# A change to a kernel

A Trainium2 kernel in raw Bass. Each change is traced through the code before it is run; then its result is given, and at the end why.

## The inputs

From the reference program:

~~~python
D_MODEL = 1024
BATCH = 1
SEQ = 1024
DEPTH = 1
CONV_DIM = D_MODEL
CONV_KERNEL = 31
POOL_DIM = D_MODEL
POOL_WINDOWS = (2, 4, 8, 16)
N_POOL_GROUPS = len(POOL_WINDOWS)
POOL_GROUP_DIM = POOL_DIM // N_POOL_GROUPS
POOL_OUT_GROUP_DIM = D_MODEL // N_POOL_GROUPS
D_FF = 2816
FFN_KERNEL = 3
IN_COLS = 2 * CONV_DIM + POOL_DIM + 2 * D_MODEL
EPS = 1e-6
kernel_name = "hybrid_gated_conformer_pool_block"
_drawn_inputs = setup_inputs
def setup_inputs(seed: int = 0) -> dict:
    key = jax.random.key(seed)
    ks = jax.random.split(key, 20)
    f32 = jnp.float32
    nrm = lambda k, shape: jax.random.normal(k, shape, f32)
    L, D = DEPTH, D_MODEL
    return {
        "x": nrm(ks[0], (BATCH, SEQ, D)),
        "w_in": nrm(ks[1], (L, D, IN_COLS)) * D ** -0.5,
        "b_in": nrm(ks[2], (L, IN_COLS)) * 0.02,
        "conv_dw_w": nrm(ks[3], (L, CONV_KERNEL, CONV_DIM)) * CONV_KERNEL ** -0.5,
        "conv_dw_b": nrm(ks[4], (L, CONV_DIM)) * 0.02,
        "conv_ln_g": 1.0 + 0.05 * nrm(ks[5], (L, CONV_DIM)),
        "conv_ln_b": 0.02 * nrm(ks[6], (L, CONV_DIM)),
        "conv_w_out": nrm(ks[7], (L, CONV_DIM, D)) * CONV_DIM ** -0.5,
        "pool_w": nrm(ks[8], (L, N_POOL_GROUPS, POOL_GROUP_DIM, POOL_OUT_GROUP_DIM)) * POOL_GROUP_DIM ** -0.5,
        "pool_scale": 1.0 + 0.05 * nrm(ks[9], (L, D)),
        "mix_w_out": nrm(ks[10], (L, D, D)) * D ** -0.5,
        "norm_mix": 1.0 + 0.05 * nrm(ks[11], (L, D)),
        "ffn_w_up": nrm(ks[12], (L, D, 2 * D_FF)) * D ** -0.5,
        "ffn_dw_w": nrm(ks[13], (L, FFN_KERNEL, 2 * D_FF)) * FFN_KERNEL ** -0.5,
        "ffn_dw_b": nrm(ks[14], (L, 2 * D_FF)) * 0.02,
        "ffn_w_down": nrm(ks[15], (L, D_FF, D)) * D_FF ** -0.5,
        "norm_ffn": 1.0 + 0.05 * nrm(ks[16], (L, D)),
        "norm_final": 1.0 + 0.05 * nrm(ks[17], (D,)),
    }
def setup_inputs(seed=0):
    import zlib
    import numpy as np
    out = dict(_drawn_inputs(seed))
    spreads = {}
    factors = {'b_in': 6.445,
     'conv_dw_b': 4.413,
     'conv_ln_g': 2.858,
     'conv_ln_b': 8.0,
     'ffn_dw_b': 4.066,
     'pool_scale': 3.492,
     'norm_ffn': 2.711}
    for name, (base, spread) in spreads.items():
        noise = np.random.default_rng([zlib.crc32(name.encode()), seed]).standard_normal(out[name].shape)
        drawn = base * np.exp(spread * noise) if base else spread * noise
        out[name] = __import__('jax').numpy.asarray(drawn.astype(out[name].dtype))
    for name, factor in factors.items():
        out[name] = (out[name] * factor).astype(out[name].dtype)
    return out
~~~

## The kernel

This version passes the check below. Parts that the changes do not touch are left out, as marked.

~~~python
EPS = 1e-6
P = 128
SEQ = 1024
HALF = SEQ // 2
PARTS = 4
PART = SEQ // PARTS
DM = 1024
KT = DM // P
TAPS = 31
PHASE = (TAPS + 1) // 2
PAD = PHASE - 1
WINDOWS = (2, 4, 8, 16)
NG = len(WINDOWS)
WPAD = max(WINDOWS)
D_FF = 2816
FT = D_FF // P
CH = 8 * P
# ... lines 18 to 76 left out
def build(nc, x, xT, wstream, wffn, pool_w, params, outT):
# ... lines 78 to 84 left out
    FIRST = ((0, PART), (PART, HALF), (HALF, SEQ))
    NF = len(FIRST)
# ... lines 87 to 89 left out
    with ctx:
# ... lines 91 to 96 left out
        def sem(name):
            return ctx.enter_context(nc.semaphore(name))
        def sems(*names):
            return [sem(n) for n in names]
        TS = KT * SEQ
        h_hi, h_lo = sb("h_hi", TS, f32r), sb("h_lo", TS, f32r)
        res = sb("res", TS)
        cv, cv_r = two_views("cv", "cv_r", TS)
# ... lines 105 to 107 left out
        GLW = 2 * (PAD + HALF)
        tmp = sb("tmp", 2 * GLW + 2 * SEQ + WPAD)
# ... lines 110 to 115 left out
        ps = ctx.enter_context(nc.psum_tensor("ps", [P, 4 * SEQ], f32))
        def slot(n, a=0, b=SEQ):
            return ps[:, n * SEQ + a:n * SEQ + b]
        def bank(n, a=0, b=HALF):
            return ps[:, n * HALF + a:n * HALF + b]
        def tile(t, i, a=0, b=SEQ):
            return t[:, bass.ds(i * SEQ + a, b - a)]
        def span(h):
            return h * HALF, (h + 1) * HALF
        def part(p):
            return p * PART, (p + 1) * PART
        def par1(name, i):
            return par[:, bass.ds(i + _cols[name], 1)]
        csum = tmp[:, 2 * GLW:2 * GLW + SEQ]
        sgb = tmp[:, 2 * GLW + SEQ:2 * GLW + 2 * SEQ]
        def apart(t):
            return t.rearrange("p (m t) -> p t m", t=2)
        def planes(t):
            return t.rearrange("p (t m) -> p t m", t=2)
        def together(t):
            return t.rearrange("p (t m) -> p m t", t=2)
        def glu(c, odd, delay=0):
            return tmp[:, bass.ds((c % 2) * GLW + odd * (PAD + HALF) + PAD - delay, HALF)]
        def glu_planes(c):
            return planes(tmp[:, bass.ds((c % 2) * GLW, GLW)])[:, :, PAD:]
        def glu_both(c, delay=0):
            return cv[:, bass.ds(c * SEQ + PAD - delay, HALF)]
        sq = [tmp[:, i * GLW:i * GLW + SEQ] for i in range(2)]
# ... lines 144 to 148 left out
        raw_ffn = [tmp[:, 0:BLOCK], res[:, 0:BLOCK]]
        raw_down = [tmp[:, 0:BLOCK], raw[:, 0:BLOCK]]
        w_sum = [tmp[:, 3 * SEQ + 64 + i * HALF:3 * SEQ + 64 + (i + 1) * HALF] for i in range(2)]
        acc_a = [raw[:, 0:SEQ], tile(res, 2), tile(res, 4)]
        acc_b = [raw[:, SEQ:2 * SEQ], tile(res, 3), tile(res, 5)]
        v1 = [res[:, 6 * SEQ + i * HALF:6 * SEQ + (i + 1) * HALF] for i in range(2)]
        u2, u3 = (res[:, 7 * SEQ + i * HALF:7 * SEQ + (i + 1) * HALF] for i in range(2))
        g_in = [tmp[:, (2 + i) * SEQ:(3 + i) * SEQ] for i in range(2)]
# ... lines 157 to 160 left out
        def moving(h_t, m_t, name, k):
# ... lines 162 to 165 left out
            return tile(h_t, 4 * row + k, *span(col))
# ... lines 167 to 182 left out
            if name[0] == "T":
                at = (int(name[1]) - 1) * BLOCK + k * HALF
                return m_t[:, at:at + SEQ].rearrange("p (k n) -> p k n", k=2)
            row, col = int(name[1]) - 1, int(name[2]) - 1
            at = (4 * row + k) * SEQ
            return h_t[:, at:at + 2 * SEQ].rearrange("p (k n) -> p k n", k=2)[:, :, col * HALF:(col + 1) * HALF]
# ... lines 189 to 194 stand in the diff
                return w_hi[:, n * CH:(n + 1) * CH], w_lo[:, n * CH:(n + 1) * CH]
            a = (n - 2) * 2 * CH
            return ga_r[:, a:a + CH], ga_r[:, a + CH:a + 2 * CH]
        nf_total = tmp[:, 2 * SEQ:3 * SEQ]
        nf_sq = [tmp[:, 3 * SEQ + i * HALF:3 * SEQ + (i + 1) * HALF] for i in range(2)]
        nf_scale = tmp[:, SEQ:SEQ + PART]
        XW = WPAD + SEQ
        px = [cv[:, 6 * SEQ:6 * SEQ + XW], ga[:, 6 * SEQ:6 * SEQ + XW]]
        pst = [tmp[:, 2 * GLW + SEQ:2 * GLW + SEQ + XW], res[:, 6 * SEQ:6 * SEQ + XW]]
        pw_raw = res[:, 4 * SEQ:6 * SEQ]
        pp_hi = [ga_r[:, i * SEQ:(i + 1) * SEQ] for i in range(2)]
        pp_lo = [ga_r[:, (2 + i) * SEQ:(3 + i) * SEQ] for i in range(2)]
        GW = 4 * P
        pw_hi = [ga_r[:, (4 + i) * SEQ:(4 + i) * SEQ + GW] for i in range(2)]
        pw_lo = [ga_r[:, (4 + i) * SEQ + GW:(4 + i) * SEQ + 2 * GW] for i in range(2)]
# ... lines 210 to 216 stand in the diff
        inverted = sem("inverted")
        s1_half, s1_out, pool_mm = sems("s1_half", "s1_out", "pool_mm")
        var_done, std_done, bc_done = sems("var_done", "std_done", "bc_done")
        def norm(i, names):
            return {"nth": i + 1} | {n: sem(f"norm{i}_{n}") for n in names}
        n1 = [norm(p, ("val", "hi", "lo_v", "lo_p")) for p in range(NF)]
        pos_sum, third_half, val_half, first_glu = sems("pos_sum", "third_half", "val_half", "first_glu")
        pads, sums, pw_hi_done, pw_lo_done, p_mean, p_hi, p_lo = sems(
            "pads", "sums", "pw_hi_done", "pw_lo_done", "p_mean", "p_hi", "p_lo")
        gated = sem("gated")
        val_out, glu_done, conv_tap, conv_last, cv_done, cs_done, gb_done = sems(
            "val_out", "glu_done", "conv_tap", "conv_last", "cv_done", "cs_done", "gb_done")
        ln = norm(NF, ("mean", "d", "sq", "sum", "n", "z"))
        h_used, z_hi, z_lo = sems("h_used", "z_hi", "z_lo")
        co_a, co_m, co_hi, co_lo = sems("co_a", "co_m", "co_hi", "co_lo")
        x1_done = sem("x1_done")
        n2_sq, n2_sum = sems("n2_sq", "n2_sum")
        n2 = [norm(NF + 1 + h, ("val", "hi", "lo_v", "lo_p")) for h in range(2)]
        x1_loaded = sem("x1_kept_most")
        x1_back = [sem(f"x1_back{i}") for i in range(2)]
        x1_last = sem("x1_kept_last")
        t_sum, t_hi, t_lo = sems("t_sum", "t_hi", "t_lo")
        f_raw = [sem(f"f_raw{i}") for i in range(2)]
# ... lines 240 to 243 left out
        g_kept = [sem(f"g_kept{i}") for i in range(3)]
        g_back = [sem(f"g_back{i}") for i in range(2)]
# ... lines 246 to 248 left out
        nf = [norm(NF + 3 + h, ("sq", "sum", "out")) for h in range(len(FINAL))]
# ... lines 250 to 252 left out
        def wait(eng, s, v):
            if not (isinstance(v, int) and v <= 0):
                eng.wait_ge(s, v)
# ... lines 256 to 258 left out
        def _(sp):
            x_s, x_d = res[:, :].rearrange("p (k n) -> p k n", k=KT), xT.rearrange("(k p) n -> p k n", p=P)
            x_p = x.rearrange("(k p) n -> p k n", p=P)
            def load_positions(k0, k1):
                sp.dma_start(x_pos[:, k0 * SEQ:k1 * SEQ].rearrange("p (k n) -> p k n", k=k1 - k0),
                             x_p[:, k0:k1, :]).then_inc(pos_loaded[k0], 16)
            def load_x(p, k0, k1):
                a, b = FIRST[p]
                sp.dma_start(x_s[:, k0:k1, a:b], x_d[:, k0:k1, a:b]).then_inc(x_loaded[p][k0], 16)
            def load_weights(n):
                s = n % 2
                sp.dma_start(raw[:, s * CH:(s + 1) * CH], wstream[n * P:(n + 1) * P, :]).then_inc(raw_loaded[s], 16)
            load_positions(0, 1)
            load_positions(1, 2)
            load_weights(0)
# ... lines 274 to 289 stand in the diff
                    sp.dma_start(raw[:, s * CH:(s + 1) * CH],
                                 wstream[bass.ds((2 * i + s) * P, P), :]).then_inc(raw_loaded[s], 16)
            o_d = outT.rearrange("(k p) n -> p k n", p=P)
            def ffn_weights(b, dst, n):
                sp.wait_ge(f_wlo, n)
# ... lines 295 to 354 left out
        def _(pool):
# ... lines 356 to 362 left out
            def split(n, s, i):
                pool.wait_ge(raw_loaded[s], 16 * (i + 1))
                wait(pool, w_used, n - 3 if isinstance(n, int) and n < N_FIRST + 2 else n - 1)
                pool.sem_inc(split_go, 1)
                r, hi, lo = (t[:, s * CH:(s + 1) * CH] for t in (raw, w_hi, w_lo))
                pool.tensor_scalar(hi, r, 1.0, 0.0, ALU.mult, ALU.add).then_inc(w_hi_done, 1)
                pool.wait_ge(w_hi_done, n + 1)
# ... lines 370 to 376 stand in the diff
                    pool.memset(cv[:, i * SEQ:i * SEQ + PAD], 0.0).then_inc(glu_done, 1)
                    pool.tensor_tensor(glu_both(i), glu(i, 0), glu(i, 1), ALU.add).then_inc(glu_done, 1)
                if what == "cs":
                    pool.wait_ge(cv_done, i + 1)
                    wait(pool, cs_done, i)
                    pool.tensor_tensor(csum, csum, tile(cv, i), ALU.add).then_inc(cs_done, 1)
                if what == "gb":
                    pool.wait_ge(s1_out, out_of(TURN["b", i]))
                    pool.tensor_tensor(tile(res, i), sgb, tile(res, i), ALU.mult).then_inc(gb_done, 1)
                if what == "lo":
                    wait(pool, pool_mm, 2 * i)
# ... lines 388 to 390 left out
                if what == "w":
                    pool.wait_ge(pw_loaded, 16)
                    wait(pool, pool_mm, 2 * (i - 1))
                    r = pw_raw[:, i * GW:(i + 1) * GW]
                    pool.tensor_scalar(pw_hi[i % 2], r, 1.0, 0.0, ALU.mult, ALU.add).then_inc(pw_hi_done, 1)
# ... lines 396 to 398 left out
            def split_first(n):
                pool.wait_ge(raw_loaded[n % 2], 16 * (n // 2 + 1))
                r, (hi, lo) = raw[:, n % 2 * CH:(n % 2 + 1) * CH], first_w(n)
                pool.tensor_scalar(hi, r, 1.0, 0.0, ALU.mult, ALU.add).then_inc(w_hi_done, 1)
                pool.wait_ge(w_hi_done, n + 1)
                pool.tensor_tensor(lo, r, hi.bitcast(f32), ALU.subtract).then_inc(w_split, 1)
            def low_halves(z, a, b, bufs, ks=range(1, KT, 2)):
                for k in ks:
                    pool.wait_ge(z["hi"], k + 1)
                    val = bufs[k % 4] if bufs else tile(res, k, a, b)
                    pool.tensor_tensor(tile(h_lo, k, a, b), val, tile(h_hi, k, a, b).bitcast(f32),
# ... lines 410 to 417 stand in the diff
                for x in BESIDE.get(n, ()):
                    beside(x[:-1], int(x[-1]))
            def splits(i0, i1):
                with pool.Fori(i0, i1) as i:
                    for s in range(2):
# ... lines 423 to 425 left out
            for n in range(FIRST_LOW, N_FFN):
                split(n, n % 2, n // 2)
                low_halves(n2[0], *span(0), None, (2 * (n - FIRST_LOW) + 1,))
            for n in range(N_FFN, N_FFN + 2):
                split(n, n % 2, n // 2)
            for n in range(N_FFN + 2, NCHUNKS):
# ... lines 432 to 434 left out
                hi, lo = up_kept(cv_r, s), up_kept(ga_r, s)
                pool.tensor_scalar(hi, raw[:, s * CH:(s + 1) * CH], 1.0, 0.0, ALU.mult, ALU.add).then_inc(w_hi_done, 1)
                pool.wait_ge(w_hi_done, n + 1)
                pool.tensor_tensor(lo, raw[:, s * CH:(s + 1) * CH], hi.bitcast(f32), ALU.subtract).then_inc(w_split, 1)
            low_halves(n2[1], *span(1), None)
            def w_low(n, src):
                pool.wait_ge(f_whi, n + 1)
                hi = ring_part(w_hi, h_hi, cv_r, ring_slot(n))
                lo = ring_part(w_lo, h_lo, ga_r, ring_slot(n))
                pool.tensor_tensor(lo, src, hi.bitcast(f32), ALU.subtract).then_inc(f_wlo, 1)
            def quarter(t, i):
                return t[:, i * HALF:(i + 1) * HALF]
            for p in range(PLAIN, FT):
# ... lines 448 to 455 left out
                pool.tensor_tensor(w_sum[0], w21, w22, ALU.add).then_inc(f_sum, 1)
                pool.wait_ge(f_sum, done + 1)
                pool.tensor_tensor(w_sum[1], w_sum[0], w11, ALU.add).then_inc(f_sum, 1)
                pool.tensor_tensor(w21, w11, w21, ALU.add).then_inc(f_sum, 1)
# ... lines 460 to 467 left out
                pool.tensor_tensor(w12, w_sum[1], w12, ALU.add).then_inc(f_sum, 1)
# ... lines 469 to 477 left out
            last = [tile(res, k, *FINAL[2]) for k in range(KT - BY_POOL, KT)]
            for j in range(BY_POOL):
                pool.tensor_scalar(last[j], last[j], par1("norm_final", KT - BY_POOL + j), None, ALU.mult).then_inc(last_gain, 1)
            pool.wait_ge(last_scale, 1)
            for j in range(BY_POOL):
                pool.wait_ge(last_gain, j + 1)
                pool.tensor_tensor(last[j], last[j], nf_scale, ALU.mult).then_inc(last_out, 1)
        @block.scalar
        def _(act):
            def deviation(z, std, var, n=HALF // P):
                act.wait_ge(var_done, z["nth"] - NF)
                act.activation(small[:, std:std + n], var[:, 0:n], ACT.Sqrt, bias=eps[:, :]).then_inc(std_done, 1)
# ... lines 490 to 496 stand in the diff
                (a, b), std = FIRST[p], POS_STD[p]
                act.wait_ge(pos_sum, b // P)
                act.activation(small[:, std:std + (b - a) // P], small[:, POS_SUMS + a // P:POS_SUMS + b // P], ACT.Sqrt,
# ... lines 500 to 506 stand in the diff
            square_sum(0)
            square_sum(1)
# ... lines 509 to 548 stand in the diff
            def read_out(turn, second, second_val, out_ap, func, **kw):
                for h in range(2):
                    act.wait_ge(*((s1_half, turn + 1) if h == 0 else (second, second_val)))
                    hold(turn)
                    act.activation(out_ap[:, h * HALF:(h + 1) * HALF], slot(1, *span(h)), func, **kw).then_inc(s1_out, 1)
            def value(c, n):
                act.wait_ge(w_used, n + 1)
                wait(act, cv_done, c - 1)
                act.activation(glu_planes(c), apart(slot(0)), ACT.Identity, bias=par1("b_in", c)).then_inc(val_out, 1)
            def gate(c, turn, n):
                if c == 6:
                    act.wait_ge(p_lo, 2 * NG)
                for h in range(2):
                    act.wait_ge(*((s1_half, turn + 1) if h == 0 else (w_used, n + 1)))
                    act.activation(planes(tile(cv, c))[:, :, h * PART:(h + 1) * PART], apart(slot(1, *span(h))),
                                   ACT.Sigmoid, bias=par1("b_in", KT + c)).then_inc(s1_out, 1)
            def gate_a(c, turn, n):
                read_out(turn, w_used, n + 1, tile(ga, c), ACT.Sigmoid, bias=par1("b_in", 3 * KT + c))
            def gate_b(c, turn, n):
                wait(act, gb_done, c)
                if isinstance(c, int) and c == 0:
                    act.wait_ge(p_mean, 2 * NG)
                read_out(turn, w_used, n + 1, sgb, ACT.Sigmoid, bias=par1("b_in", 4 * KT + c))
            def pool_in(t, turn, n):
                wait(act, p_lo, 2 * (t // 2))
                read_out(turn, w_used, n + 1, px[t % 2][:, WPAD:], ACT.Identity, bias=par1("b_in", 2 * KT + t))
            def pool_hi(g):
                for j in range(2):
                    act.wait_ge(p_mean, 2 * g + j + 1)
                    wait(act, pool_mm, 2 * g)
                    act.activation(pp_hi[j], px[j][:, WPAD:], ACT.Copy).then_inc(p_hi, 1)
            def pool_out(g, turn):
                for m in range(2):
                    read_out(turn + m, pool_mm, 2 * g + m + 1, tile(res, 2 * g + m), ACT.Copy, scale=par1("scale", 2 * g + m))
# ... lines 583 to 598 left out
            def ln_squares(c0, c1):
                for c in range(c0, c1):
                    act.wait_ge(ln["d"], c + 1)
                    wait(act, ln["sum"], c - 1)
                    act.activation(sq[c % 2], tile(cv, c), ACT.Square).then_inc(ln["sq"], 1)
# ... lines 604 to 607 left out
            deviation(ln, 16, slot(3), KT)
            def ln_silu(c0, c1):
                for c in range(c0, c1):
                    act.wait_ge(ln["n"], c + 1)
                    act.activation(tile(cv, c), tile(cv, c), ACT.Silu, bias=par1("ln_b", c), scale=par1("ln_g", c)).then_inc(ln["z"], 1)
# ... lines 613 to 618 left out
            act.activation(tile(ga, KT - 1), slot(0), ACT.Sigmoid, bias=par1("b_in", 4 * KT - 1)).then_inc(s1_out, 2)
            for c in range(KT):
                act.wait_ge(*((h_used, c + 1) if c < KT - 1 else (w_used, N_OUT)))
                act.wait_ge(ln["z"], c + 1)
                act.activation(tile(h_hi, c), together(tile(cv, c)), ACT.Copy).then_inc(z_hi, 1)
            act.wait_ge(gb_done, KT - 1)
            act.activation(sgb, slot(1), ACT.Sigmoid, bias=par1("b_in", 5 * KT - 1)).then_inc(s1_out, 2)
            act.wait_ge(z_lo, KT)
            xr = xT.rearrange("(k p) n -> p k n", p=P)
            with act.Fori(0, KT // 2) as i:
                for j in range(2):
                    act.wait_ge(co_m, 2 * i + j + 1)
                    act.activation(tile(cv_r, 2 * i + j), tile(res, 2 * i + j), ACT.Copy).then_inc(co_hi, 1)
                act.wait_ge(co_lo, 2 * i + 2)
                act.dma_start(res[:, bass.ds(2 * i * SEQ, 2 * SEQ)].rearrange("p (k n) -> p k n", k=2),
# ... lines 634 to 637 left out
            def x1_square(t):
# ... lines 639 to 641 left out
                wait(act, n2_sum, t - 1)
                act.activation(sq2(t), half, ACT.Square).then_inc(n2_sq, 1)
                act.dma_start(kept[:, m, h * HALF:(h + 1) * HALF], half).then_inc(x1_last if h else x1_loaded, 16)
            def norm2_high(h, k):
                act.wait_ge(n2[h]["val"], k + 1)
                act.activation(tile(h_hi, k, *span(h)), tile(res, k, *span(h)), ACT.Copy).then_inc(n2[h]["hi"], 1)
# ... lines 648 to 657 left out
            def t_high(name, n_sum, src):
# ... lines 659 to 662 left out
                act.activation(four(cv_r, 2 * at), src, ACT.Copy).then_inc(t_hi, 1)
            def first_a(p, need):
# ... lines 665 to 667 left out
                act.activation(acc_a[p % 3], slot(2 * (p % 2)), ACT.Identity, bias=par1("ffn_b", p),
                               scale=par1("ffn_w", p * 3 + 2)).then_inc(f_acca, 1)
            def first_b(p, need):
# ... lines 671 to 673 left out
                act.activation(acc_b[p % 3], slot(2 * (p % 2) + 1), ACT.Identity, bias=par1("ffn_b", p + FT),
                               scale=par1("ffn_w", (p + FT) * 3 + 2)).then_inc(f_accb, 1)
# ... lines 676 to 678 left out
            def w_high(n, src):
# ... lines 680 to 685 left out
                act.activation(ring_part(w_hi, h_hi, cv_r, ring_slot(n)), src, ACT.Copy).then_inc(f_whi, 1)
# ... lines 687 to 699 left out
            def gated_high(f):
# ... lines 701 to 705 left out
                act.activation(g_tile(h_hi, cv_r, f), g_in[f % 2].rearrange("p (k n) -> p k n", k=2), ACT.Copy).then_inc(g_hi, 1)
            for h in range(2):
                act.wait_ge(n2[h]["lo_v"], KT // 2)
# ... lines 709 to 712 left out
            t_high("T1", 1, four(res, 0, 0))
# ... lines 714 to 716 left out
            t_high("T3", 2, four(res, 0, 1))
            for j in range(2):
                pair_high(PLAIN, j)
            t_high("T4", 4, four(res, 4, 0))
            pair_high(PLAIN, 2)
            act.wait_ge(t_lo, 4)
            for p in range(PLAIN, FT):
# ... lines 724 to 739 left out
                act.activation(v1[p % 2], slot(2 * (p % 2), 0, HALF), ACT.Copy).then_inc(f_v1, 1)
# ... lines 741 to 772 left out
            for m in range(4):
                act.wait_ge(dn_ev, KT + m + 1)
                wait(act, half_sum, m - 1)
                act.activation(nf_total if m == 0 else tmp[:, 3 * SEQ:4 * SEQ], tile(res, m), ACT.Square).then_inc(half_sq, 1)
            act.wait_ge(half_sum, 3)
            for f in range(len(FINAL)):
                n = FINAL[f][1] - FINAL[f][0]
                for m in range(4):
# ... lines 781 to 784 left out
                    act.activation(nf_sq[t % 2][:, 0:n], tile(res, 4 + m, *FINAL[f]), ACT.Square).then_inc(nf[f]["sq"], 1)
                    if f and m == 0:
                        deviation(nf[f - 1], 8 * (f - 1), bank(6, 4 * (f - 1)), (4, 2)[f - 1])
            deviation(nf[2], 16, bank(6, 8), 2)
            act.wait_ge(bc_done, nf[2]["nth"] + 1)
            act.activation(nf_scale, bank(1, 0, PART), ACT.Copy).then_inc(last_scale, 1)
        @block.vector
        def _(dve):
            def invert(z, std, n=HALF // P):
                dve.wait_ge(std_done, z["nth"])
                dve.reciprocal(small[:, std + n:std + 2 * n], small[:, std:std + n]).then_inc(inverted, 1)
            def normed(p, shared):
                z, (a, b) = n1[p], FIRST[p]
# ... lines 798 to 811 stand in the diff
                low(KT - 1)
            def settled(z, shared):
                dve.wait_ge(z["lo_v"], KT // 2 if shared else KT)
                if shared:
                    dve.wait_ge(z["lo_p"], KT // 2)
            dve.wait_ge(consts, 5)
            for c in range(2):
                for odd in range(2):
                    a = c * GLW + odd * (PAD + HALF)
                    dve.memset(tmp[:, a:a + PAD], 0.0).then_inc(pads, 1)
            dve.memset(csum, 0.0).then_inc(pads, 1)
# ... lines 823 to 828 stand in the diff
            for t in px + pst:
                dve.memset(t[:, 0:WPAD], 0.0).then_inc(pads, 1)
            taps_w = par[:, _cols["conv_w"]:_cols["conv_w"] + KT * TAPS].rearrange("p (c t) -> p c t", c=KT)
            both = both_w[:, :].rearrange("p (c t) -> p c t", c=KT)
# ... lines 833 to 849 stand in the diff
                acc_b, acc_e, acc_o = bank(4), bank(5), bank(6)
                n = 0
                for u in range(PHASE):
                    if u == at:
                        between()
                    back = PHASE - 1 - u
                    sums = [(acc_b, glu_both(c, back), both_w[:, bass.ds(c * PHASE + u, 1)]),
                            (acc_e, glu(c, 0, back), par1("conv_w", c * TAPS + 2 * u))]
                    if back:
                        sums.append((acc_o, glu(c, 1, back - 1), par1("conv_w", c * TAPS + 2 * u + 1)))
                    for acc, x, w in sums:
                        if u == 0:
                            dve.tensor_scalar(acc, x, w, None, ALU.mult).then_inc(conv_tap, 1)
                        else:
                            dve.wait_ge(conv_tap, base + n - 2)
                            out = x if acc is acc_o and back == 1 else acc
                            dve.scalar_tensor_tensor(out=out, in0=x, scalar=w, in1=acc, op0=ALU.mult,
                                                     op1=ALU.add).then_inc(conv_tap, 1)
                        n += 1
                even, odd = (cv[:, bass.ds(c * SEQ + i * HALF, HALF)] for i in range(2))
                bias = par1("conv_b", c)
                dve.wait_ge(conv_tap, base + n)
                dve.tensor_tensor(odd, acc_b, glu(c, 1), ALU.subtract).then_inc(conv_last, 1)
                dve.scalar_tensor_tensor(out=even, in0=glu(c, 1, 1), scalar=bias, in1=acc_e, op0=ALU.add,
                                         op1=ALU.add).then_inc(conv_last, 1)
                dve.wait_ge(conv_last, 2 * c + 2)
                dve.scalar_tensor_tensor(out=odd, in0=odd, scalar=bias, in1=acc_e, op0=ALU.add,
# ... lines 877 to 882 left out
            def pool_mean(g):
                w = WINDOWS[g]
                for j in range(2):
                    dve.wait_ge(s1_out, out_of(TURN["p", 2 * g + j]))
                    src, d, n = px[j], 1, 0
                    while d < w:
                        added(dve.tensor_tensor(pst[n][:, WPAD:], src[:, WPAD:], src[:, WPAD - d:WPAD - d + SEQ], ALU.add))
                        src, d, n = pst[n], 2 * d, 1 - n
                    e = _cols["edge"] + g * WPAD
                    added(dve.tensor_tensor(src[:, WPAD:2 * WPAD], src[:, WPAD:2 * WPAD], par[:, e:e + WPAD], ALU.mult))
                    dve.scalar_tensor_tensor(out=px[j][:, WPAD:], in0=src[:, WPAD:], scalar=1.0 / w, in1=px[j][:, WPAD:],
                                             op0=ALU.mult, op1=ALU.subtract).then_inc(p_mean, 1)
# ... lines 895 to 904 left out
            dve.tensor_tensor(csum, csum, tile(cv, KT - 1), ALU.add).then_inc(cs_done, 1)
            dve.wait_ge(ln["mean"], 2)
            def centre(c):
                dve.tensor_tensor(tile(cv, c), tile(cv, c), slot(2), ALU.subtract).then_inc(ln["d"], 1)
            def add_square(squared, summed, k):
                dve.wait_ge(squared, k + 1)
                wait(dve, summed, k)
                if k == 0:
                    dve.tensor_copy(csum, sq[0]).then_inc(summed, 1)
                else:
                    dve.tensor_tensor(csum, csum, sq[k % 2], ALU.add).then_inc(summed, 1)
# ... lines 916 to 922 left out
            for c in range(KT):
                dve.tensor_tensor(tile(cv, c), tile(cv, c), slot(2), ALU.mult).then_inc(ln["n"], 1)
            for c in range(KT):
                dve.wait_ge(z_hi, c + 1)
                dve.tensor_tensor(tile(h_lo, c), together(tile(cv, c)), tile(h_hi, c).bitcast(f32), ALU.subtract).then_inc(z_lo, 1)
            dve.wait_ge(s1_out, out_of(TURN["a", KT - 1]))
            dve.wait_ge(gb_done, KT)
            with dve.Fori(0, KT // 2) as i:
                for j in range(2):
                    m = 2 * i + j
                    dve.wait_ge(w_used, N_OUT + m + 1)
                    dve.tensor_tensor(tile(ga, m), slot(j), tile(ga, m), ALU.mult).then_inc(co_a, 1)
                    dve.wait_ge(co_a, m + 1)
                    dve.tensor_tensor(tile(res, m), tile(ga, m), tile(res, m), ALU.add).then_inc(co_m, 1)
                    dve.wait_ge(co_hi, m + 1)
                    dve.tensor_tensor(tile(ga_r, m), tile(res, m), tile(cv_r, m).bitcast(f32), ALU.subtract).then_inc(co_lo, 1)
            dve.wait_ge(xre_loaded, 16 * (KT // 2))
            def x1_add(t):
# ... lines 941 to 943 left out
                dve.tensor_tensor(half, bank(t % 4), half, ALU.add).then_inc(x1_done, 1)
            def add_square2(t):
# ... lines 946 to 950 left out
                else:
                    dve.wait_ge(n2_sum, t)
                    dve.tensor_tensor(csum[:, a:b], csum[:, a:b], sq2(t), ALU.add).then_inc(n2_sum, 1)
            def norm2(h, k):
# ... lines 955 to 958 left out
                dve.scalar_tensor_tensor(out=half, in0=half, scalar=par1("norm_ffn", k), in1=slot(2, *span(h)),
                                         op0=ALU.mult, op1=ALU.mult).then_inc(z["val"], 1)
                if k % 2:
                    dve.wait_ge(z["hi"], k)
                    dve.tensor_tensor(tile(h_lo, k - 1, *span(h)), tile(res, k - 1, *span(h)),
                                      tile(h_hi, k - 1, *span(h)).bitcast(f32), ALU.subtract).then_inc(z["lo_v"], 1)
# ... lines 965 to 986 left out
            dve.tensor_tensor(b22, b11, b22, ALU.add).then_inc(t_sum, 1)
# ... lines 988 to 993 left out
            def taps(p, f, acc, started, first_tap, done, s):
                dve.wait_ge(started, p + 1)
                for d, s_done in ((1, first_tap), (2, done)):
                    dve.scalar_tensor_tensor(out=acc[:, d:], in0=slot(s, 0, SEQ - d), scalar=par1("ffn_w", f * 3 + 2 - d),
                                             in1=acc[:, d:], op0=ALU.mult, op1=ALU.add).then_inc(s_done, 1)
# ... lines 999 to 1005 left out
            def gate(p):
                dve.wait_ge(f_gelu, p + 1)
                dve.wait_ge(f_cb, p + 1)
                dve.tensor_tensor(acc_b[p % 3], acc_a[p % 3], acc_b[p % 3], ALU.mult).then_inc(f_g, 1)
            def gated_low(f):
                dve.wait_ge(g_hi, f + 1)
                dve.tensor_tensor(g_tile(h_lo, ga_r, f), g_in[f % 2].rearrange("p (k n) -> p k n", k=2),
                                  g_tile(h_hi, cv_r, f).bitcast(f32), ALU.subtract).then_inc(g_lo, 1)
# ... lines 1014 to 1020 left out
            for p in range(PLAIN, FT):
# ... lines 1022 to 1056 left out
                dve.tensor_tensor(pc, u2, pc, ALU.add).then_inc(f_post, 1)
# ... lines 1058 to 1064 left out
            def evict(n):
# ... lines 1066 to 1070 left out
                dve.tensor_tensor(tile(res, m), slot(m % 4), tile(res, m), ALU.add).then_inc(dn_ev, 1)
# ... lines 1072 to 1081 left out
            for m in range(4):
                dve.wait_ge(half_sq, m + 1)
                if m:
                    wait(dve, half_sum, m - 1)
                    dve.tensor_tensor(nf_total, nf_total, tmp[:, 3 * SEQ:4 * SEQ], ALU.add).then_inc(half_sum, 1)
            def last_add(f, m):
# ... lines 1088 to 1091 left out
                dve.tensor_tensor(x, bank(t % 6, 0, FINAL[f][1] - FINAL[f][0]), x, ALU.add).then_inc(x2_done, 1)
            def last_square(f, m):
# ... lines 1094 to 1096 left out
                dve.tensor_tensor(nf_total[:, a:b], nf_total[:, a:b], nf_sq[(4 * f + m) % 2][:, 0:b - a], ALU.add).then_inc(nf[f]["sum"], 1)
            def final(f, k):
                if k == 0:
                    dve.wait_ge(bc_done, nf[f]["nth"])
                t = tile(res, k, *FINAL[f])
                dve.scalar_tensor_tensor(out=t, in0=t, scalar=par1("norm_final", k),
                                         in1=bank((7, 7, 0)[f], 0, FINAL[f][1] - FINAL[f][0]),
                                         op0=ALU.mult, op1=ALU.mult).then_inc(nf[f]["out"], 1)
# ... lines 1105 to 1117 left out
        def _(pe):
# ... lines 1119 to 1122 left out
            def half_tile(s, out, h, mov_hi, mov_lo, ready=None):
                for k in range(KT):
# ... lines 1125 to 1127 left out
                    last = three(out, w_hi[:, c:c + P], w_lo[:, c:c + P],
                                 tile(mov_hi, k, *span(h)), tile(mov_lo, k, *span(h)), k == 0, k == KT - 1)
                return last
            def project(n, s, dst, mov_hi, mov_lo, ready=None, half_sem=None):
                pe.wait_ge(w_split, n + 1)
                for h in range(2):
                    last = half_tile(s, slot(dst, *span(h)), h, mov_hi, mov_lo, ready)
                    if h or half_sem:
                        last.then_inc(w_used if h else half_sem, 1)
            def pair_part(n, dst, a, b, ready, used=None, half_sem=None, between={}):
# ... lines 1138 to 1140 left out
                for k, j in blocks:
# ... lines 1142 to 1148 left out
                    last = three(slot(dst + j, a, b), w_hi[:, c:c + P], w_lo[:, c:c + P],
                                 tile(h_hi, k, a, b), tile(h_lo, k, a, b), k == 0, k == KT - 1)
# ... lines 1151 to 1172 left out
            def low_of(z, shared):
                if not shared:
                    return lambda k: (z["lo_v"], k + 1)
                return lambda k: (z["lo_p"] if k % 2 else z["lo_v"], k // 2 + 1)
            pe.wait_ge(consts, 5)
            def broadcast1(p):
                broadcast(n1[p], n1_scale[p], POS_STD[p])
            def keep_busy(n):
                for _ in range(n):
                    nc.tensor.matmul(bank(0, 0, P), ones[:, :], ident[:, :], start=True, stop=True)
            def first(n, k, dst, a, b):
# ... lines 1184 to 1195 stand in the diff
                if k == LATE:
# ... lines 1197 to 1203 stand in the diff
                    last = first(n, k, n, *FIRST[1])
# ... lines 1205 to 1211 stand in the diff
            for k in range(KT):
                pe.wait_ge(*low_of(n1[2], True)(k))
                for n in range(2):
                    last = first(n, k, n, *span(1))
                    if k == KT - 1:
                        last.then_inc(w_used, 1)
            for k in range(KT):
                last = first(2, k, 3, *span(1))
# ... lines 1220 to 1222 left out
            for h in range(2):
                pe.wait_ge(s1_out, 2 * turn + h - 1)
                for k in range(KT):
                    last = first(N_FIRST - 1, k, 1, *span(h))
                last.then_inc(w_used if h else s1_half, 1)
            def through_slot1(kind_n, s, turn):
                pe.wait_ge(w_split, kind_n + 1)
                for h in range(2):
                    wait(pe, s1_out, 2 * turn + h - 1)
# ... lines 1232 to 1238 stand in the diff
                pe.wait_ge(p_lo, 2 * (g + 1))
                for m in range(2):
                    for h in range(2):
                        pe.wait_ge(s1_out, 2 * (turn + m) + h - 1)
                        for k in range(2):
                            c = (2 * k + m) * P
                            last = three(slot(1, *span(h)), pw_hi[g % 2][:, c:c + P], pw_lo[g % 2][:, c:c + P],
# ... lines 1246 to 1258 left out
                        through_slot1(2 * c + N_PAIRS + j, j, 2 * c + T_PAIRS + j)
            gate_pairs(PAIR0, MEAN_AT)
            for h in range(2):
                mean_of(slot(2, *span(h)), csum[:, h * HALF:(h + 1) * HALF], (cs_done, KT), ln["mean"])
            gate_pairs(MEAN_AT, MEAN_AT + 1)
            variance(slot(3), [((ln["sum"], KT), csum)], var_done, KT)
# ... lines 1265 to 1271 stand in the diff
            for k in range(KT):
                for h in range(2):
                    c = CH + k * P
                    last = three(slot(1, *span(h)), w_hi[:, c:c + P], w_lo[:, c:c + P], tile(h_hi, k, *span(h)),
                                 tile(h_lo, k, *span(h)), k == 0, k == KT - 1)
# ... lines 1277 to 1293 left out
            pairs(N_OUT, ((s1_out, out_of(TURN["a", KT - 1])), (s1_out, out_of(TURN["b", KT - 1]))), co_a, h_hi, h_lo, lambda h, k: (z_lo, k + 1))
            def variance2(h):
                variance(slot(3, *span(h)), [((n2_sum, KT * (h + 1)), csum[:, h * HALF:(h + 1) * HALF])], var_done)
            def broadcast2(h):
                broadcast(n2[h], slot(2, *span(h)), 32 + 8 * h)
            def half_job(out, a_hi, a_lo, h, ks, mov_hi, mov_lo, ready=None, used=True):
                for k in ks:
                    if ready:
                        pe.wait_ge(*ready(k))
                    last = three(out, a_hi[:, k * P:(k + 1) * P], a_lo[:, k * P:(k + 1) * P], tile(mov_hi, k, *span(h)),
                                 tile(mov_lo, k, *span(h)), k == 0, k == KT - 1)
                if KT - 1 in ks and used:
                    last.then_inc(w_used, 1)
            def mix(t, ks=range(KT)):
# ... lines 1308 to 1311 left out
                half_job(bank(t % 4), w_hi[:, c:c + CH], w_lo[:, c:c + CH], t // KT, ks, cv_r, ga_r,
# ... lines 1313 to 1323 left out
            def up(p, i, h):
# ... lines 1325 to 1328 left out
                half_job(slot(2 * p + i, *span(h)), a_hi, a_lo, h, range(KT), h_hi, h_lo, low_of(n2[h], True), h == 1)
# ... lines 1330 to 1345 left out
            def ring_tile(n, k):
                c = slice(k * P, (k + 1) * P)
                return ring_part(w_hi, h_hi, cv_r, ring_slot(n))[:, c], ring_part(w_lo, h_lo, ga_r, ring_slot(n))[:, c]
            def product(p, j, out, first):
# ... lines 1350 to 1352 left out
                for k in range(4):
                    a_hi, a_lo = ring_tile(n, k)
                    mm = three(out, a_hi, a_lo, moving(h_hi, cv_r, name, k), moving(h_lo, ga_r, name, k),
# ... lines 1356 to 1490 left out
~~~

## The check

Each version is built for the chip and then run in the instruction-level simulator with its race detector on. The run must end, and the outputs must be finite and agree with the reference within bounds. A version can fail by a data race, a semaphore race, a deadlock, NaN or inf, wrong values, a read of memory that it has not written, or a refusal by the build. The simulator fills memory that was never written with NaN and refuses most reads of bytes that still belong to an earlier tile.

## Change 1, to the kernel above

~~~diff
--- before.py
+++ after.py
@@ -189,6 +189,9 @@
         x_pos = cv
         n1_scale = [slot(2, a, b) for a, b in FIRST]
         POS_SUMS, POS_STD = 48, (0, 4, 8)
+        first_sig = tile(cv, 5)
+        def n1_val(p, k):
+            return slot(3, k % 4 * PART, (k % 4 + 1) * PART) if p < NF - 1 else tile(res, k, *FIRST[p])
         N_FIRST = 4
         def first_w(n):
             if n < 2:
@@ -210,7 +213,7 @@
         gain_loaded, par_loaded, pw_loaded, out_stored = sems("gain_loaded", "par_loaded", "pw_loaded", "out_stored")
         xre_loaded = sem("xre_loaded")
         x_loaded = [{k: sem(f"x_loaded{p}{k}") for k in ((0,) if p == 1 else (0, 4))} for p in range(NF)]
-        pos_loaded = {k: sem(f"pos_loaded{k}") for k in (0, 1, 2, 4)}
+        pos_loaded = {k: sem(f"pos_loaded{k}") for k in (0, 1, 2, 3, 4, 6)}
         raw_loaded = [sem(f"raw_loaded{s}") for s in range(2)]
         split_go, w_hi_done, w_split, w_used = sems("split_go", "w_hi_done", "w_split", "w_used")
         consts, act_go, root_ready = sems("consts", "act_go", "root_ready")
@@ -274,16 +277,18 @@
             load_x(0, 0, 4)
             load_x(0, 4, KT)
             load_weights(1)
-            load_positions(2, 4)
+            load_positions(2, 3)
+            load_positions(3, 4)
             load_x(1, 0, KT)
             sp.wait_ge(w_split, 1)
             load_weights(2)
+            load_positions(4, 6)
+            load_positions(6, KT)
+            load_x(2, 0, 4)
             sp.dma_start(par[:, KT:], params[:, KT:]).then_inc(par_loaded, 16)
-            load_positions(4, KT)
-            load_x(2, 0, 4)
-            load_x(2, 4, KT)
             sp.wait_ge(w_split, 2)
             load_weights(3)
+            load_x(2, 4, KT)
             with sp.Fori(2, NCHUNKS // 2) as i:
                 for s in range(2):
                     sp.wait_ge(w_split, 2 * i + s - 1)
@@ -370,7 +375,7 @@
                 pool.tensor_tensor(lo, r, hi.bitcast(f32), ALU.subtract).then_inc(w_split, 1)
             def beside(what, i):
                 if what == "glu":
-                    pool.wait_ge(val_out, i + 1)
+                    pool.wait_ge(val_out, i)
                     pool.wait_ge(s1_out, out_of(TURN["g", i]))
                     pool.tensor_tensor(glu_planes(i), glu_planes(i), planes(tile(cv, i)), ALU.mult).then_inc(gated, 1)
                     pool.wait_ge(gated, i)
@@ -410,8 +415,9 @@
                                        ALU.subtract).then_inc(z["lo_p"], 1)
             for n in range(N_FIRST - 1):
                 split_first(n)
-            low_halves(n1[2], *FIRST[2], None)
+            low_halves(n1[2], *FIRST[2], None, (1, 3))
             split_first(N_FIRST - 1)
+            low_halves(n1[2], *FIRST[2], None, (5, 7))
             for n in range(2, 2 * LOOSE):
                 if n >= N_FIRST:
                     split(n, n % 2, n // 2)
@@ -490,7 +496,7 @@
             def root_table():
                 act.activation(small[:, 63:64], eps[:, :], ACT.Sqrt).then_inc(root_ready, 1)
             def square_sum(k):
-                act.wait_ge(pos_loaded[k if k < 2 else 2 if k < 4 else 4], 16)
+                act.wait_ge(pos_loaded[k if k < 4 else k // 2 * 2], 16)
                 x_k, at = x_pos[:, k * SEQ:(k + 1) * SEQ], POS_SUMS + k
                 act.activation(x_k, x_k, ACT.Square, accum_out=small[:, at:at + 1]).then_inc(pos_sum, 1)
             def deviation1(p):
@@ -500,7 +506,7 @@
                                bias=eps[:, :], scale=1.0 / DM).then_inc(std_done, 1)
             def high1(p, k):
                 act.wait_ge(n1[p]["val"], k + 1)
-                act.activation(tile(h_hi, k, *FIRST[p]), tile(res, k, *FIRST[p]), ACT.Copy).then_inc(n1[p]["hi"], 1)
+                act.activation(tile(h_hi, k, *FIRST[p]), n1_val(p, k), ACT.Copy).then_inc(n1[p]["hi"], 1)
             act.dma_start(par[:, 0:KT], params[:, 0:KT]).then_inc(gain_loaded, 16)
             act.wait_ge(consts, 5)
             root_table()
@@ -509,40 +515,38 @@
             deviation1(0)
             for k in range(KT):
                 high1(0, k)
-                if k in (5, 6):
-                    square_sum(k - 3)
-            deviation1(1)
+                if k in (3, 4):
+                    square_sum(k - 1)
+                if k == 4:
+                    deviation1(1)
             for k in range(KT):
                 high1(1, k)
-            for k in range(4, KT):
-                square_sum(k)
+                if k >= 4:
+                    square_sum(k)
             deviation1(2)
-            def first_value(c, h):
-                out = planes(tmp[:, c * GLW:(c + 1) * GLW])[:, :, PAD + h * PART:PAD + (h + 1) * PART]
-                act.activation(out, apart(slot((0, 3)[c], *span(h))), ACT.Identity,
-                               bias=par1("b_in", c)).then_inc(val_out if h else val_half, 1)
             def first_gate(h):
-                act.activation(planes(tile(cv, 0))[:, :, h * PART:(h + 1) * PART], apart(slot(1, *span(h))),
+                act.activation(planes(first_sig)[:, :, h * PART:(h + 1) * PART], apart(slot(1, *span(h))),
                                ACT.Sigmoid, bias=par1("b_in", KT)).then_inc(s1_out, 1)
+            def second_value(h):
+                out = planes(tmp[:, GLW:2 * GLW])[:, :, PAD + h * PART:PAD + (h + 1) * PART]
+                act.activation(out, apart(slot(3, *span(h))), ACT.Identity, bias=par1("b_in", 1)).then_inc(val_out if h else val_half, 1)
             act.wait_ge(par_loaded, 16)
             act.wait_ge(pads, 4)
             act.wait_ge(s1_half, 1)
             first_gate(0)
-            first_value(0, 0)
             high1(2, 0)
             high1(2, 1)
             act.wait_ge(third_half, 1)
-            first_value(1, 0)
+            second_value(0)
             for k in range(2, KT):
                 high1(2, k)
             act.wait_ge(w_used, 2)
             first_gate(1)
-            first_value(0, 1)
             act.wait_ge(n1[2]["lo_v"], KT // 2)
             act.wait_ge(n1[2]["lo_p"], KT // 2)
             act.dma_start(pw_raw, pool_w).then_inc(pw_loaded, 16)
             act.wait_ge(w_used, 3)
-            first_value(1, 1)
+            second_value(1)
             def hold(i):
                 if not isinstance(i, int):
                     act.sem_inc(act_go, 1)
@@ -798,14 +802,15 @@
                 def low(k):
                     if not (shared and k % 2):
                         dve.wait_ge(z["hi"], k + 1)
-                        dve.tensor_tensor(tile(h_lo, k, a, b), tile(res, k, a, b), tile(h_hi, k, a, b).bitcast(f32),
+                        dve.tensor_tensor(tile(h_lo, k, a, b), n1_val(p, k), tile(h_hi, k, a, b).bitcast(f32),
                                           ALU.subtract).then_inc(z["lo_v"], 1)
                 dve.wait_ge(bc_done, z["nth"])
                 for k in range(KT):
-                    x_k = tile(res, k, a, b)
                     if k in x_loaded[p]:
                         dve.wait_ge(x_loaded[p][k], 16)
-                    dve.scalar_tensor_tensor(out=x_k, in0=x_k, scalar=par1("norm_mix", k), in1=n1_scale[p],
+                    if p < NF - 1 and k >= 4:
+                        dve.wait_ge(z["lo_v"], k - 3)
+                    dve.scalar_tensor_tensor(out=n1_val(p, k), in0=tile(res, k, a, b), scalar=par1("norm_mix", k), in1=n1_scale[p],
                                              op0=ALU.mult, op1=ALU.mult).then_inc(z["val"], 1)
                     if k:
                         low(k - 1)
@@ -823,6 +828,8 @@
             dve.wait_ge(gain_loaded, 16)
             for p in range(NF):
                 invert(n1[p], POS_STD[p], (FIRST[p][1] - FIRST[p][0]) // P)
+                if p == 1:
+                    settled(n1[0], False)
                 normed(p, p == NF - 1)
             settled(n1[NF - 1], True)
             dve.wait_ge(par_loaded, 16)
@@ -833,17 +840,21 @@
             dve.tensor_copy(both[:, :, 0:1], taps_w[:, :, 0:1]).then_inc(pads, 1)
             dve.tensor_tensor(both[:, :, 1:], taps_w[:, :, 1::2], taps_w[:, :, 2::2], ALU.add).then_inc(pads, 1)
             dve.wait_ge(pads, 11)
-            dve.wait_ge(val_out, 1)
-            dve.wait_ge(s1_out, 2)
-            dve.tensor_tensor(glu_planes(0), glu_planes(0), planes(tile(cv, 0)), ALU.mult).then_inc(first_glu, 1)
-            dve.wait_ge(first_glu, 1)
             dve.memset(cv[:, 0:PAD], 0.0).then_inc(first_glu, 1)
-            dve.tensor_tensor(glu_both(0), glu(0, 0), glu(0, 1), ALU.add).then_inc(first_glu, 1)
-            dve.wait_ge(val_half, 2)
+            for h in range(2):
+                a = PAD + h * PART
+                dve.wait_ge(s1_out, h + 1)
+                dve.scalar_tensor_tensor(out=planes(tmp[:, 0:GLW])[:, :, a:a + PART], in0=apart(slot(0, *span(h))),
+                                         scalar=par1("b_in", 0), in1=planes(first_sig)[:, :, h * PART:(h + 1) * PART],
+                                         op0=ALU.add, op1=ALU.mult).then_inc(first_glu, 1)
+                dve.wait_ge(first_glu, 2 * h + 2)
+                even, odd = (tmp[:, i * (PAD + HALF) + a:i * (PAD + HALF) + a + PART] for i in range(2))
+                dve.tensor_tensor(cv[:, a:a + PART], even, odd, ALU.add).then_inc(first_glu, 1)
+            dve.wait_ge(val_half, 1)
             def conv(c, between=(), at=None):
                 base = c * (3 * PHASE - 1)
                 if isinstance(c, int) and c == 0:
-                    dve.wait_ge(first_glu, 3)
+                    dve.wait_ge(first_glu, 5)
                 else:
                     dve.wait_ge(glu_done, 2 * c)
                 wait(dve, cv_done, c)
@@ -1184,12 +1195,14 @@
                 hi, lo = first_w(n)
                 return three(slot(dst, a, b), hi[:, k * P:(k + 1) * P], lo[:, k * P:(k + 1) * P], tile(h_hi, k, a, b),
                              tile(h_lo, k, a, b), k == 0, k == KT - 1)
-            keep_busy(18)
+            keep_busy(14)
             broadcast1(0)
-            keep_busy(6)
+            keep_busy(12)
             pe.wait_ge(w_split, 1)
-            LATE = 4
+            LATE = 6
             for k in range(KT + LATE):
+                if k == KT + 1:
+                    broadcast1(1)
                 if k < KT:
                     pe.wait_ge(n1[0]["lo_v"], k + 1)
                     first(0, k, 0, *FIRST[0])
@@ -1197,7 +1210,6 @@
                     pe.wait_ge(w_split, 2)
                 if k >= LATE:
                     first(1, k - LATE, 1, *FIRST[0])
-            broadcast1(1)
             for k in range(KT):
                 pe.wait_ge(n1[1]["lo_v"], k + 1)
                 for n in range(2):
@@ -1205,7 +1217,7 @@
             last.then_inc(s1_half, 1)
             pe.wait_ge(w_split, 3)
             for k in range(KT):
-                if k == 4:
+                if k == 3:
                     broadcast1(2)
                 last = first(2, k, 3, *span(0))
             last.then_inc(third_half, 1)
@@ -1232,7 +1244,10 @@
                     last = half_tile(s, slot(1, *span(h)), h, h_hi, h_lo)
                     last.then_inc(w_used if h else s1_half, 1)
             def value(c, n, s):
-                wait(pe, val_out, c)
+                if c == 2:
+                    pe.wait_ge(first_glu, 4)
+                else:
+                    pe.wait_ge(val_out, c - 1)
                 project(n, s, 0, h_hi, h_lo)
             def pool_map(g, turn):
                 pe.wait_ge(pw_lo_done, g + 1)
@@ -1265,7 +1280,7 @@
             through_slot1(2 * (MEAN_AT + 1) + N_PAIRS, 0, 2 * (MEAN_AT + 1) + T_PAIRS)
             broadcast(ln, slot(2), 16)
             through_slot1(2 * (MEAN_AT + 1) + N_PAIRS + 1, 1, 2 * (MEAN_AT + 1) + T_PAIRS + 1)
-            pe.wait_ge(val_out, KT)
+            pe.wait_ge(val_out, KT - 1)
             project(N_OUT - 2, 0, 0, h_hi, h_lo)
             pe.wait_ge(w_split, N_OUT)
             pe.wait_ge(s1_out, out_of(TURN["b", KT - 2]))
~~~

### Trace

1. The hunks in order.
 - Names: `first_sig = tile(cv, 5)`; `n1_val(p, k)` puts normed values of parts 0 and 1 in PSUM slot 3 (columns 3072 to 4095, banks 6 and 7), part 2 in `res`.
 - `pos_loaded` gains keys 3 and 6.
 - SP: loads split and reordered; `params` and `load_x(2, 4, KT)` come later.
 - Pool: the glu wait on `val_out` drops by one; part 2 low halves are divided around `split_first(3)`.
 - ACT: `square_sum` index, `high1` source, new interleaving, `first_value` removed, `second_value` added.
 - DVE: `low` reads and the norm writes `n1_val`, with a wait on `lo_v`; `settled(n1[0], False)` before part 1; channel 0's glu is done in halves from PSUM.
 - PE: `keep_busy` counts, LATE 6, broadcasts moved, `val_out` waits changed.

2. Position loads. SP issues 0, 1, 2, 3, then `load_positions(4, 6)` and `load_positions(6, KT)`. `square_sum(k)` waits `pos_loaded[k if k < 4 else k // 2 * 2]`: k=4,5 give 4, k=6,7 give 6. Keys match the loads. `square_sum` order on ACT is 0, 1, 2 (k=3), 3 (k=4), then 4 to 7. `deviation1(1)` follows k=4 and waits `pos_sum, b // P` = 4, already met by the four sums. `deviation1(2)` waits 8. All close.

3. SP stalls. `load_weights(2)` needs `w_split` 1, from `split_first(0)`, which needs raw 0 only. `load_weights(3)` needs `w_split` 2, from `split_first(1)`. `first_w(0)` and `first_w(1)` need no PE. `load_x(2, 4, KT)` after it is awaited by DVE in part 2 at k=4. Nothing before `w_split` 2 depends on it. `split_first(2)` writes `ga_r` and needs `load_weights(2)`, ahead. Params are issued before `load_weights(3)`; ACT waits `par_loaded`. The loop load waits `w_split` 3 and more for later chunks. No cycle here.

4. Does the ACT–DVE–PE chain in part 0 turn? DVE writes val k, then low(k-1). For k=4 it waits `lo_v` 1, which is low(0), issued at k=1. For k=7 it waits `lo_v` 4, low(3), issued at k=4. Since low(k) is subtracted after `z["hi"]` k+1, ACT's read of the slot is also done. The four PSUM parts of 256 columns, k%4, are therefore reused safely. low(k-1) needs hi k, issued by ACT after val k. ACT at k=3 stops for position 2 sums, which need only DMA. At k=4, `deviation1(1)` needs four sums. Progress holds.

 Part 1: FIRST[1] is (256, 512), width 256, which fits. `settled(n1[0], False)` waits `lo_v` 8, so part 0 readers are finished. `invert(n1[1])` waits `std_done` 2. `settled` sits after invert; it is met by earlier DVE work.

5. PE broadcasts. `broadcast1(1)` now falls at k=9, after `first(1, 2, ...)` at k=8. At k=8 the first loop awaits nothing new; k=0..7 awaited `lo_v` 1 to 8. It waits `inverted`, presumably, left out; DVE inverts part 1 after part 0's normed is issued, which needs only ACT's `deviation1(1)`, itself early. No cycle. Its target is `n1_scale[1]` = slot(2, 256, 512), bank 4. Part 0's scale is slot(2, 0, 256), the same bank 4. Is DVE reading bank 4 while PE writes? The inversion of part 1 follows part 0's `scalar_tensor_tensor` instructions on the DVE queue. PE waits `lo_v` 8 at k=7 before the broadcast at k=9, and low(7) depends on `hi` 8, thus on val 8, the last scale read. This closes.

 `broadcast1(2)` at k=3 of the chunk 2 loop targets slot(2, 512, 1024), bank 5. Part 1 reads bank 4. Separate banks.

6. PE writes into slot 3 by `first(2, k, 3, *span(0))`, bank 6. n1_val holds part 0 and part 1 values in slot 3: k%4 of 0,1 in bank 6 and 2,3 in bank 7. PE reaches that loop after waiting `lo_v` 8 of part 1. low(7) and all earlier lows are complete by count, and each followed its `hi`. So every read by ACT and DVE of bank 6 is finished. `span(1)` into bank 7 later, also fine.

 Collisions inside part 0: DVE writes val k and ACT reads val k-1 in the same bank? Val 1 (bank 6, columns 256 to 511) can be written by DVE while ACT reads val 0 (bank 6, columns 0 to 255). The order on DVE: val 0; val 1 with no wait on hi 1; then low(0). ACT's `high1(0, 0)` waits only for val 1 count. DVE's next instruction, val 1, has no wait against ACT's read. Its only waits are `k in x_loaded[p]` and `k >= 4`. 7. Can the two accesses of step 6 be ordered by anything else? `high1(0, 0)` reads slot(3, 0, 256) after `val` reaches 1. DVE's val 1 writes slot(3, 256, 512) and waits on neither `hi` nor `lo_v`. Both lie in bank 6 on all 128 partitions, and both become ready when val 0 ends. The bytes are disjoint, so there is no overlap of values. The Trainium skill's PSUM page says, however, that ScalarE and VectorE may not access one bank and quadrant at once, reads against reads included, even at disjoint columns, and that the chip does not arbitrate. The same happens for val 3 against `high1(0, 2)` in bank 7, and for low(0), which reads bank 6 while ACT may read val 1 there. The suspicion stands: a pair in one bank with no order.

8. `first_sig` in cv tile 5. `square_sum(5)` uses that tile on ACT ahead of `high1(1, 7)`, and `first_gate` writes it later on ACT, after the wait on `s1_half` 1, which PE raises after `lo_v` 8 of part 1 and so after `hi` 8. `px[0]` begins at tile 6. Tile 0 is free for the DVE memset and glu sums because `std_done` 3 came after all eight squares. This closes.

9. Channel 0 glu. `in0=apart(slot(0, *span(h)))` is [P, 2, 256], matching the out and in1 planes; only one tensor input is PSUM. `s1_out` 1 follows `s1_half` 1, placed on the last k=7 matmul for n=1, after n=0's. `s1_out` 2 follows `w_used` 2, both span(1) projections. `first_glu` counts: memset 1, product 2, sum 3, product 4, sum 5; waits 2*h+2 are 2 and 4, and conv's 5 matches. The PE wait of 4 for c=2 comes after both reads of slot 0. The sums write cv columns 15 to 270 and 271 to 526, equal to `glu_both(0)`.

10. `val_out` now counts c=1 as 1, so Pool's wait of i, PE's c-1 and the final KT-1 = 7 agree. `val_half` gets its one required increment from `second_value(0)`, which frees bank 6 before conv uses `acc_o`.

11. Pool order. low_halves (1, 3) wait `hi` 2 and 4. ACT reaches `high1(2, 2)` after `third_half`, which needs `w_split` 3, already done by `split_first(2)`. `split_first(3)` follows with no PE dependence, then (5, 7). `lo_p` still counts odd k in order. No cycle.

12. Weighing. Counts, loads, buffer reuse and legality all close. What remains is steps 6 and 7: ACT reads and DVE accesses to banks 6 and 7 are unordered from the second trip of part 0, and the waits added only guard slot reuse. The check names a PSUM bank conflict among data races. Whether its detector flags a ScalarE and VectorE pair on disjoint columns is not settled by the printed lines, so a pass stays possible, and the failure to forecast is this conflict.

Verdict before the run: it fails with a data race (chance of passing: 45 in 100).

### Result

The version failed with a data race.

~~~text
PsumBankConflict: PSUM bank conflict (core 0): Activation READ(ps) and the earlier DVE WRITE(ps) both use PSUM bank 6, partitions 0-31, and nothing orders them: the earlier instruction is DVE instruction #8 and engine Activation is only synchronized with DVE instructions through #7.
Prior Instruction I-2752 : DVE TensorScalarPtr out=[dt.float32@ps_set+3328:[[4096, 128], [1, 256]]] in=[dt.float32@res_set+1024:[[8192, 128], [1, 256]], dt.float32@par_set+1:[[584, 128], [1, 1]], dt.float32@ps_set+2048:[[4096, 128], [1, 256]]] op0=AluOpType.mult reverse0=False op1=AluOpType.mult reverse1=False apply_transpose=False is_tensor_scalar_addr=False is_scalar_tensor_tensor=True is_tensor_tensor_scan=False negate_second_output=False  update:S[norm0_val]++1
Current Instruction I-1385 : ACT Activation wait:S[norm0_val]>=1 out=[dt.float32r@h_hi_set:[[8192, 128], [1, 256]]] in=[dt.float32@ps_set+3072:[[4096, 128], [1, 256]], 0, 1, 0] func=ActivationFunctionType.Copy  update:S[norm0_hi]++1
~~~

## Trying a fix

Steps 6 and 7 found this fault. The message's ACT read at `ps` column 3072 is `high1(0, 0)`; the unordered DVE write at 3328 is val 1, both in bank 6. Instead of a wait serialising every pair, each of the four buffers can get its own bank: 6, 7, 1 and 3.

~~~diff
--- before.py
+++ after.py
@@ -192,5 +192,5 @@
         first_sig = tile(cv, 5)
         def n1_val(p, k):
-            return slot(3, k % 4 * PART, (k % 4 + 1) * PART) if p < NF - 1 else tile(res, k, *FIRST[p])
+            return bank((6, 7, 1, 3)[k % 4], 0, PART) if p < NF - 1 else tile(res, k, *FIRST[p])
         N_FIRST = 4
         def first_w(n):
~~~

Different buffers now never share a bank, while reuse of one buffer is ordered by `hi`, `lo_v` at k >= 4 and `settled`. The projections of parts 0 and 1 use banks 0 and 2, and the scales use bank 4. PE enters banks 1 and 3 only for part 2, after `lo_v` 8 of part 1. The risk is a left-out use of those banks inside `broadcast`, or a later fault in the reordered start-up that the first one hid; both look less likely than a pass. Chance of passing: 80 in 100.

The patched version passed the check.

The run confirms that the `PsumBankConflict` is gone and that no later fault showed; the patched version was not run on a chip. The patch cures the fault: it takes no part of the change back and adds no wait, but it occupies banks 1 and 3 during parts 0 and 1. The other place is `normed`, where waits on `hi` could order the same-bank accesses; that was not tried.

## Why change 1 failed

Two engines that access one PSUM bank and quadrant must be ordered, even at disjoint columns; the Trainium skill's PSUM page and the message both rest on this. Before the change the values stood in `res`, in SBUF, outside that rule. A run on a chip could go wrong: the page measures `PSUM_COLLISION` and wrong reads for overlapping accesses.

The trace in hindsight. Steps 6 and 7 decided it, and they hold. One sentence of step 12 is false: the check does not name a PSUM bank conflict; as printed it names only a data race, and the result shows that such a conflict is reported under that heading.

Step 12's doubt, whether the detector flags disjoint columns, is settled: it does. The further pairs in step 7, val 3 against `high1(0, 2)` and `low(0)` against ACT's read of val 1, follow from the code but were not reported; the patched version separates both by bank. Step 5 rested on the left-out body of `broadcast` ("presumably, left out"); the patched version leaves those broadcasts as they were, and it passed.

To carry over. When a change moves values that two engines hand to each other from SBUF into PSUM, check order per bank and quadrant, not per byte range. A wait that guards only slot reuse does not order the producer's next write against the consumer's read of a neighbour in the same bank.
